# A change to a kernel

A Trainium2 kernel in Tile. Each change is traced through the code before it is run; then its result is given, and at the end why.

## The inputs

From the reference program:

~~~python
D_MODEL = 1024
BATCH = 1
SEQ = 256
DEPTH = 2
HEAD_DIM = 64
H_GDN = (3 * D_MODEL) // (8 * HEAD_DIM)
H_MOBA = D_MODEL // (4 * HEAD_DIM)
H_MLSTM = D_MODEL // HEAD_DIM - H_GDN - H_MOBA
W_GDN = H_GDN * HEAD_DIM
W_MOBA = H_MOBA * HEAD_DIM
W_MLSTM = H_MLSTM * HEAD_DIM
MIX_WIDTH = W_GDN + W_MOBA + W_MLSTM
CONV_WIDTH = 4
GDN_CHUNK = 64
MLSTM_CHUNK = 64
MOBA_BLOCK = 256
MOBA_TOPK = 3
MOBA_Q_BLOCK = 128
D_FF = 2816
N_SUB = 3
ALPHA = (2 * DEPTH) ** 0.25
BETA_INIT = (8 * DEPTH) ** -0.25
ADA_INIT = 0.1
LN_EPS = 1e-5
NORM_EPS = 1e-6
IN_SIZES = [3 * W_GDN, H_GDN, H_GDN, W_GDN,
            3 * W_MOBA,
            2 * W_MLSTM, W_MLSTM, H_MLSTM, H_MLSTM, W_MLSTM]
IN_SPLITS = [int(s) for s in np.cumsum(IN_SIZES)[:-1]]
D_IN = int(sum(IN_SIZES))
N_MEM = 256
DA_HEADS = 4
DA_HEAD_DIM = 64
DA_V_DIM = 2 * DA_HEAD_DIM
DA_WIDTH = DA_HEADS * DA_V_DIM
HG_HEADS = 4
HG_DK = 128
HG_DV = 128
HG_WIDTH = HG_HEADS * HG_DV
HG_CHUNK = 64
HG_MIN_FORGET = 1e-20
def setup_inputs(seed=0):
    out = dict(first_inputs(seed))
    for name, value in second_inputs(seed + 1).items():
        if name != "x":
            out[name + "_2"] = value
    return out
def setup_inputs(seed=0):
    import zlib
    import numpy as np
    out = dict(_drawn_inputs(seed))
    spreads = {}
    factors = {'gdn_norm': 25.454,
     'mlstm_i_bias': 64.0,
     'mlstm_norm': 7.145,
     'da_lambda_2': 3.352,
     'da_norm_g_2': 21.668,
     'hg_lb_fwd_2': 8.0,
     'hg_lb_bwd_2': 23.265,
     'hg_norm_g_2': 29.475,
     'conv_b_2': 6.688,
     'mem_2': 2.938,
     'w_mem_kv_2': 2.975}
    for name, (base, spread) in spreads.items():
        noise = np.random.default_rng([zlib.crc32(name.encode()), seed]).standard_normal(out[name].shape)
        drawn = base * np.exp(spread * noise) if base else spread * noise
        out[name] = __import__('jax').numpy.asarray(drawn.astype(out[name].dtype))
    for name, factor in factors.items():
        out[name] = (out[name] * factor).astype(out[name].dtype)
    return out
~~~

## The kernel

This version passes the check below. Parts that the changes do not touch are left out, as marked.

~~~python
import itertools
import math
from contextlib import ExitStack, nullcontext
import numpy as np
import concourse.bass as bass
import concourse.tile as tile
from concourse import mybir
F32 = mybir.dt.float32
F32R = mybir.dt.float32r
U8 = mybir.dt.uint8
AF = mybir.ActivationFunctionType
ALU = mybir.AluOpType
AX = mybir.AxisListType
PSUM = bass.MemoryType.PSUM
P = 128
D = 1024
S = 256
KT = D // P
DFF = 2816
NG = DFF // 256
CH = 2048
GW = 384 + 24
ALPHA = 4 ** 0.25
LN_EPS = 1e-5
NORM_EPS = 1e-6
# ... lines 26 to 30 left out
def _small(i):
    out = []
    for l in range(2):
# ... lines 34 to 39 left out
        out.append((f"gnorm{l}", _fcols(np.tile(i["gdn_norm"][l], 2))))
# ... lines 41 to 96 left out
def _win1(w):
# ... lines 98 to 102 left out
    first = np.ascontiguousarray(_chunks_cols(w[:, gates], GW)[0].reshape(P, 2, -1).transpose(1, 0, 2))
# ... lines 104 to 106 left out
    last = _chunks_cols(t[:, n:n + P], P)[0]
# ... lines 108 to 126 left out
ADA = [i + j for i in range(8) for j in (0, 8)] + list(range(16, 24))
# ... lines 128 to 130 left out
def _win2(w):
    c = lambda n, t, m=1: np.arange(n * 512 + t * P, n * 512 + (t + m) * P)
    ff, fb, q, hi, hg, dq, dk, dv, mx = 4, 5, 3, 6, 7, 0, 1, 2, 8
# ... lines 134 to 188 left out
    for _ in weaver(tasks, width):
        pass
class Chunk:
    def __init__(self, net, n, ring):
        self.net, self.raw, self.half, self.ring, self.parts = net, [], n // 2, ring, []
    def hi(self, late=False):
        t, m = self.ring.parts.tile([P, CH // 2], F32R, tag="hi", name="hi"), self.half
        self.net.pin(self.net.nc.scalar.copy(t[:, :m], self.raw[len(self.parts)]), late)
        self.parts.append((t,))
    def lo(self, late=False):
        i, m = [len(p) for p in self.parts].index(1), self.half
        (h,) = self.parts[i]
        t = self.ring.parts.tile([P, CH // 2], F32R, tag="lo", name="lo")
        self.net.pin(self.net.nc.vector.tensor_tensor(out=t[:, :m], in0=self.raw[i], in1=h[:, :m].bitcast(F32), op=ALU.subtract), late)
        self.parts[i] = (h, t)
    def split(self):
        self.hi()
        self.lo()
# ... lines 207 to 209 left out
class Down:
    def __init__(self, net, y, n):
        self.net, self.y, self.n, self.i = net, y, n, 0
        self.kept = []
    def add(self, c, hh, hl):
        i, n = self.i, self.n
        self.i += 1
        self.kept.append((i, c, hh, hl))
# ... lines 218 to 220 left out
        elif i == n - 1:
# ... lines 222 to 226 left out
    def part(self, t, columns):
        mm = self.net.nc.tensor.matmul
        for i, c, hh, hl in self.kept:
            for kk in range(2):
                h, l = (x[kk][:, t * P:(t + 1) * P] for x in (hh, hl))
                w = [(self.y[2 * t + j], *c(kk * D + j * 512, 512)) for j in columns]
                for y, wh, _ in w:
                    mm(y, h, wh, start=i == 0 and kk == 0, stop=False)
                for y, _, wl in w:
                    mm(y, h, wl, start=False, stop=False)
# ... lines 237 to 248 stand in the diff
    def __init__(self, ctx, tc, a, soff, off):
        self.tc, self.nc, self.a = tc, tc.nc, a
        self.soff, self.off = soff, off
        self.where = {}
        nc = tc.nc
        ent = ctx.enter_context
        self.const = ent(tc.tile_pool(name="const", bufs=1))
        self.ring = Ring(tc, ent, "main", 3, 5)
        self.xp = ent(tc.tile_pool(name="xp", bufs=1))
        self.rp = ent(tc.tile_pool(name="rp", bufs=1))
        self.r = ent(tc.tile_pool(name="xap", bufs=1)).tile([P, 2, D], F32, name="res")
        self.rows_made = []
        self.tmp = ent(tc.tile_pool(name="tmp", bufs=2))
        self.adap = ent(tc.tile_pool(name="adap", bufs=2))
        self.dram = ent(tc.tile_pool(name="kvd", bufs=1, space=bass.MemoryType.DRAM))
        self.kv, self.kv_todo = {}, [(l, n) for l in range(2) for n in range(4)]
# ... lines 265 to 271 stand in the diff
    def load_small(self):
        nc, small, src = self.nc, self.small, self.a["small"]
# ... lines 274 to 286 left out
    def constants(self, pool, j):
        nc = self.nc
        for kind, dt in (("consts", F32), ("masks", U8), ("sels", F32R)):
# ... lines 290 to 297 left out
            else:
                with self.tc.tile_pool(name="mskf", bufs=1) if j == 2 else nullcontext(self.rp) as tmp:
                    f = tmp.tile([P, CH] if j < 2 else [P, n], F32, name="mskf", tag="r")[:m, :n]
# ... lines 301 to 304 left out
    def cs(self, name):
        return self.where[name]
    mk = cs
    def sel(self, f):
        return self.cs("sel")[:, 10 - 2 * f:10 - 2 * f + P]
# ... lines 310 to 316 stand in the diff
        ring = ring or self.ring
        c, t = Chunk(self, n, ring), self.load(src, n, ring)
        c.raw = [t[:, :n // 2], t[:, n // 2:n]]
        return c
    def chunk(self, src, n=CH, ring=None):
        c = self.begin(src, n, ring)
        c.split()
        c.split()
        return c
    def ahead(self, srcs, first, beside):
        self.first = cs = [self.begin(*src) for src in srcs]
        do = [iter((c.hi, c.lo, c.hi, c.lo)) for c in cs]
        for i in first:
            next(do[i])()
        self.todo = {k: [next(do[i]) for i in v] for k, v in beside.items()}
    def between(self, step):
        for do in self.todo.pop(step, ()):
            do(late=True)
    def pin(self, i, late=True):
        if late:
            self.tc.keep_in_program_order(i)
    def mm3(self, out, wh, wl, xh, xl, start, stop):
        mm = self.nc.tensor.matmul
        mm(out, wh, xh, start=start, stop=False)
        mm(out, wl, xh, start=False, stop=False)
        mm(out, wh, xl, start=False, stop=stop)
    def load_c(self, pool):
        nc, a = self.nc, self.a
        self.cb = pool.tile([P, D], F32, name="cb")
        c, one = self.cb[:1], self.temp("sq")[:1, :P]
        nc.sync.dma_start(c, a["c"][0:1, :])
        nc.vector.memset(one, 1.0)
        for j in range(2):
# ... lines 350 to 370 stand in the diff
        b = self.sm(f"ada_b{l}")[:, s * 24:(s + 1) * 24]
        v = nc.vector
        if part == 0:
            v.tensor_tensor(out=acc[:, 0:16], in0=acc[:, 0:16], in1=b[:, 0:16], op=ALU.add)
            v.tensor_scalar(out=acc[:, 8:16], in0=acc[:, 8:16], scalar1=1.0, scalar2=None, op0=ALU.add)
        else:
            f = 1.0 if s == 1 else 0.5
            v.tensor_tensor(out=acc[:, 16:24], in0=acc[:, 16:24], in1=b[:, 16:24], op=ALU.add)
            v.tensor_scalar(out=acc[:, 16:24], in0=acc[:, 16:24], scalar1=1.0, scalar2=f, op0=ALU.add, op1=ALU.mult)
        return acc
    def new_x(self):
        return [self.xp.tile([P, KT, S], F32R, tag=t, name=t) for t in ("xh", "xl")]
    def make_xf(self, f, src, A, B, xh, xl, between=lambda: None):
        nc = self.nc
        t = self.temp("xm")
        to = lambda t: self.pin(nc.scalar.activation(out=t, in_=src[:, f], func=AF.Identity, scale=A[:, f:f + 1], bias=B[:, f:f + 1]))
# ... lines 387 to 389 left out
        self.pin(nc.vector.tensor_tensor(out=xl[:, f], in0=t, in1=xh[:, f].bitcast(F32), op=ALU.subtract))
    def start(self, c1, w, ada):
# ... lines 392 to 394 left out
        r = self.rp.tile([P, KT, S], F32, tag="r", name="r")
        xh, xl = self.new_x()
        with ExitStack() as ctx:
            ring = Ring(self.tc, ctx.enter_context, "s", 4, 6)
# ... lines 399 to 405 stand in the diff
                    nc.sync.dma_start(r[:, f:f + 2].rearrange("p k s -> p (k s)"), a["xT"][:, f * S:(f + 2) * S])
                c = self.begin(w[f], ring=ring)
                mod, b = self.ada_out[0, 0], self.sm("ada_b0")
                pair = mod[:, f:f + 9:8]
                self.pin(v.tensor_tensor(out=pair, in0=pair, in1=b[:, f:f + 9:8], op=ALU.add))
                self.pin(v.tensor_scalar(out=mod[:, 8 + f:9 + f], in0=mod[:, 8 + f:9 + f], scalar1=1.0, scalar2=None, op0=ALU.add))
                c.hi(True)
                def rest():
                    c.lo(True)
                    c.hi(True)
                    c.lo(True)
# ... lines 417 to 423 stand in the diff
        self.pin(self.nc.scalar.copy(hi, src), late)
        self.nc.vector.tensor_tensor(out=lo, in0=src, in1=hi.bitcast(F32), op=ALU.subtract)
    def first_products(self, pw, xh, xl, also=lambda k: None):
        w = lambda i, k: [(pw[i], n, *self.first[i](k * 256 + n * P, P)) for n in range(2)]
        last = len(pw) - 1
        for k in range(KT):
            also(k)
            self.products_k(k, sum((w(i, k) for i in range(last)), []), xh, xl)
            if k < KT // 2:
                self.products_k(k, w(last, k), xh, xl)
        for k in range(KT // 2, KT):
            self.products_k(k, w(last, k), xh, xl)
    def products_k(self, k, w, xh, xl):
# ... lines 437 to 441 left out
        for p, n, wh, wl in w:
            mm(p[:, n * S:(n + 1) * S], wh, xl[:, k], start=False, stop=k == KT - 1 and n == 1)
    def ffn(self, wa, wb, xh, xl, conv, extra, fill, gate, made=()):
        nc = self.nc
# ... lines 446 to 452 stand in the diff
            up = lambda g: [self.chunk(wa[n]) for n in range(max(2 * g, ready), 2 * g + 2) if n < 2 * NG]
            for g in range(NG):
                if g < len(made):
                    pab = made[g]
                elif g == 0:
# ... lines 458 to 460 left out
                else:
                    pab = pab[2:] if g == 1 and not made else []
                    pab += [pwt() for _ in cs]
                    for c, pw in zip(cs, pab[-len(cs):]):
                        for n in range(2):
                            self.gemm_b(pw, c, xh, xl, n)
                cs = up(g + 1)
# ... lines 468 to 475 stand in the diff
                    for n in range(2):
                        self.conv3(conv, h[:, n * S:(n + 1) * S], pab[0][:, n * S:(n + 1) * S], 2 * g + n)
# ... lines 478 to 483 left out
                self.split(h, hh, hl)
                held.append((self.begin(wb[g], ring=ring if g or not made else None), *((t[:, :S], t[:, S:]) for t in (hh, hl))))
                if g >= len(made) // 2 - 1:
                    for c, *_ in held:
                        for _ in range(2):
                            c.hi(bool(made) and g < len(made) or conv is not None and g == 0)
                            c.lo(conv is not None and g == 0)
                extra(g, side)
                if gate is not None and g == NG - 3:
                    gate = self.row(gate, F.tile([P, D], F32, bufs=1, tag="gate", name="gate"))
                if fill and g == 3:
                    mem = self.memory(side, *(F.tile([P, KT, S], F32R, bufs=1, tag=t, name=t) for t in ("memh", "meml")))
# ... lines 496 to 504 stand in the diff
            cs = [(l, n, self.chunk(self.a[f"wkv{l}"][n])) for l, n in self.kv_todo[:k]]
            del self.kv_todo[:k]
            halves = itertools.chain(*(self.kv_chunk(F, l, n, c, *mem, pwt, out) for l, n, c in cs))
            def run(k=None):
                for _ in itertools.islice(halves, k):
                    pass
            return run
        return begin
    def kv_chunk(self, F, l, n, c, mmh, mml, pwt, out):
        pw = pwt()
        for j in range(4):
# ... lines 516 to 518 left out
            else:
                self.gemm_a(pw, c, mmh, mml, 256, ts=(j // 2,), ks=ks)
# ... lines 521 to 527 left out
    def conv3(self, l, out, ps, f):
# ... lines 529 to 531 left out
        nc.scalar.activation(out=out, in_=ps, func=AF.Identity, scale=w[1], bias=self.sm(f"cb{l}")[:, f:f + 1])
        nc.vector.scalar_tensor_tensor(out=out[:, 1:], in0=ps[:, :S - 1], scalar=w[0], in1=out[:, 1:], op0=ALU.mult, op1=ALU.add)
        nc.vector.scalar_tensor_tensor(out=out[:, :S - 1], in0=ps[:, 1:], scalar=w[2], in1=out[:, :S - 1], op0=ALU.mult, op1=ALU.add)
    def table(self, name):
        if self.loaded != name:
            with self.tc.issue_after(self.silu.ins):
                self.tc.keep_in_program_order(self.nc.scalar.preload_act_table_set(name))
        self.loaded = None
    def temp(self, name, dt=F32):
        return self.tmp.tile([P, S], dt, bufs={"sq": 3, "xm": 4}.get(name, 1), tag=name, name=name)
    def row(self, cols, out):
        d = self.dram.tile([1, D], F32, name=f"row{len(self.rows_made)}")
        self.rows_made.append(d)
# ... lines 545 to 547 left out
    def rows(self, j):
        t = self.rp.tile([P, 2 * D], F32, tag="r", name="rows")
        self.nc.sync.dma_start(t, self.a["rows"][j:j + 1, :].partition_broadcast(P))
# ... lines 551 to 570 stand in the diff
            bn = self.stats()
# ... lines 572 to 608 stand in the diff
    def norm(self, y, gate, banks, fill, A, B, first=0, again=None):
        nc = self.nc
        self.normal(y, gate, again)
        self.between(-1)
        xh, xl = self.new_x()
        def each(f, p):
            t = self.temp("xm")
            a, b = A[:, f:f + 1], B[:, f:f + 1]
            nc.scalar.activation(out=xh[:, f], in_=p, func=AF.Identity, scale=a, bias=b)
            if f % 2 == 0:
                nc.vector.tensor_scalar(out=t, in0=p, scalar1=a, scalar2=b, op0=ALU.mult, op1=ALU.add)
            else:
                nc.scalar.activation(out=t, in_=p, func=AF.Identity, scale=a, bias=b)
            nc.vector.tensor_tensor(out=xl[:, f], in0=t, in1=xh[:, f].bitcast(F32), op=ALU.subtract)
            self.between(f)
        self.feature_major(banks, fill, first, each)
        return xh, xl
    def residual(self, rows):
        v = self.nc.vector
        for t in range(2):
            r = self.r[:, t]
            if rows is None:
                self.pin(v.tensor_scalar(out=r, in0=r, scalar1=ALPHA, scalar2=None, op0=ALU.mult))
                continue
            self.pin(v.scalar_tensor_tensor(out=r, in0=r, scalar=ALPHA, in1=rows[0], op0=ALU.mult, op1=ALU.mult))
            self.pin(v.scalar_tensor_tensor(out=r, in0=rows[1], scalar=ALPHA, in1=r, op0=ALU.mult, op1=ALU.add))
# ... lines 635 to 641 left out
    def gemm_b(self, pw, c, xh, xl, n, width=256, ks=range(KT)):
        for k in ks:
            self.mm3(pw[:, n * S:(n + 1) * S], *c(k * width + n * P, P), xh[:, k], xl[:, k], k == 0, k == KT - 1)
    def gemm_a(self, pw, c, xh, xl, width, ts=(0, 1), ks=range(KT)):
# ... lines 646 to 654 left out
    def rsqrt(self, src, scale, eps, last=False):
# ... lines 656 to 666 left out
        hi, lo = (self.temp(k, F32R)[:p, :n] for k in ("s1", "s2"))
# ... lines 668 to 675 left out
    def spread(self, out, sel, parts):
        for i, p in enumerate(parts):
            self.nc.tensor.matmul(out, sel, p, start=i == 0, stop=i == 1)
    def conv_silu(self, ps, taps, nf, f, dst, apart=None):
# ... lines 680 to 682 left out
        nc.scalar.activation(out=t, in_=ps, func=AF.Copy, scale=w(3))
# ... lines 684 to 692 left out
    def mixer1(self, l, xh, xl, extra, keep, gate):
        nc, a = self.nc, self.a
        v, sc, mm = nc.vector, nc.scalar, nc.tensor.matmul
        cs = self.cs
        with ExitStack() as ctx:
            M = ctx.enter_context(self.tc.tile_pool(name="m1", bufs=1, reuse_waits="tile"))
            W = ctx.enter_context(self.tc.tile_pool(name="m1v", bufs=2, reuse_waits="tile"))
            py = lambda: self.psy.tile([P, 512], F32, tag="y", name="py")
# ... lines 701 to 707 stand in the diff
            pg, pw0 = [pwt(), pwt()], pz()
            for k in range(KT):
                wh, wl = (ga, gb)[k // 4](k % 4 * GW, GW)
                for t in range(2):
                    ah, al = xh[:, k, t * P:(t + 1) * P], xl[:, k, t * P:(t + 1) * P]
                    for i, (x, w) in enumerate(((ah, wh), (ah, wl), (al, wh))):
                        mm(pg[t][:, :GW], x, w, start=k == 0 and i == 0, stop=k == KT - 1 and i == 2)
                self.products_k(k, [(pw0, n, *c0(k * 256 + n * P, P)) for n in range(2)], xh, xl)
            self.table("natural_log_exp_and_others")
            G = M.tile([P, 2, 24], F32, tag="G", name="G")
            bias = self.sm(f"gbias{l}")
            for t in range(2):
                v.tensor_tensor(out=G[:, t, 0:18], in0=pg[t][:, 384:402], in1=bias, op=ALU.add)
# ... lines 721 to 731 left out
            sc.activation(out=s0, in_=s0, func=AF.Exp, scale=-1.0)
# ... lines 733 to 741 left out
            gl = M.tile([P, 2, 12], F32, tag="gl", name="gl")
# ... lines 743 to 745 left out
            nb = M.tile([P, 2, 6], F32, tag="nb", name="nb")
# ... lines 747 to 760 left out
            def feature_tile(f, ps):
# ... lines 762 to 766 left out
                elif f < 8:
                    sc.copy(bq[:, f - 6], ps)
                elif f < 10:
                    for j, r in enumerate(HALVES):
                        sc.copy(bk[2 * (f - 8) + j][r], ps[r])
                elif f < 13:
                    self.conv_silu(ps, self.sm(f"gconv{l}"), 9, f - 4, vf[:, f - 10])
                elif f < 16:
                    self.conv_silu(ps, self.sm(f"mconv{l}"), 6, f - 13, mq[:, f - 13])
                elif f < 19:
                    self.conv_silu(ps, self.sm(f"mconv{l}"), 6, f - 13, self.temp("xm"), mk[2 * (f - 16):2 * (f - 16) + 2])
                elif f < 22:
                    sc.activation(out=zo[:, f - 16], in_=ps, func=AF.Tanh, scale=0.5)
                else:
                    t = zo[:, f - 22]
                    sc.activation(out=t, in_=ps, func=AF.Tanh, scale=0.5)
                    v.scalar_tensor_tensor(out=t, in0=t, scalar=1.0, in1=ps, op0=ALU.add, op1=ALU.mult)
            def tiles(n, c):
                if n == 0:
                    pw = pw0
                else:
                    pw = pz() if n == 1 else pwt()
                    for j in range(2):
                        self.gemm_b(pw, c, xh, xl, j)
                        if j == 0:
# ... lines 792 to 798 stand in the diff
                pw = pwt()
                for t in range(2):
                    self.gemm_a(pw, c, xh, xl, 256, ts=(t,))
# ... lines 802 to 810 left out
            def products():
                win = lambda n: (a[f"win{l}"][n],)
                todo = [(tiles, n, win(n)) for n in range(5)] + [(tokens, 12, win(12))]
                todo += [(tiles, n, win(n)) for n in range(5, 12)]
                todo += [(odd, None, (a[f"win_odd{l}"], KT * P))] + [(None, None, (a[f"wout{l}"][0],))]
                cs = [None]
                for i, (do, n, _) in enumerate(todo[:-1]):
                    cs.append(self.chunk(*todo[i + 1][2]))
                    yield from do(n, cs[i])
                cs_out.append(cs[-1])
# ... lines 821 to 823 left out
            def more(n):
                nonlocal done
                for _ in range(n):
# ... lines 827 to 829 left out
            def beside(chain, every):
                for i, _ in enumerate(chain):
                    if i % every == every - 1:
                        more(1)
            upto(1)
            L = M.tile([P, 6, 384], F32, tag="L", name="L")
# ... lines 836 to 844 stand in the diff
                mm(d[:, 256:384], cs("gt"), R[:, 256:384], start=False, stop=True)
                sc.activation(out=L[:, h], in_=d[:, 0:384], func=AF.Exp)
# ... lines 847 to 849 left out
            keep()
            upto(6)
            self.gdn_norm_qk(pss, qk, gk, py)
            for n in range(3):
                more(1)
                for h in (2 * n, 2 * n + 1):
                    self.gdn_scores(h, gk[h], qk[:, 3 + h // 2], L, An, nb, py)
                lw = L[:, 2 * n:2 * n + 2]
                for b in (0, 256):
                    v.tensor_tensor(out=lw[:, :, b:b + P], in0=lw[:, :, b:b + P], in1=cs("le")[:, None, :].to_broadcast([P, 2, P]), op=ALU.mult)
            DT = M.tile([P, 12, P], F32, tag="DT", name="DT")
            D = self.rp.tile([P, 12, P], F32, tag="r", name="D")
            heads = [self.moba_head(h, W, bq[:, h // 2], bk[h], vb, pz, bq[:, h // 2]) for h in range(4)]
            beside(weaver([self.gdn_invert(i0, W, An, D, DT, py) for i0 in (0, 4, 8)] + heads, 5), 2)
            upto(15)
            for f in range(3):
                p = py()
                for b in range(2):
                    nc.tensor.transpose(p[:, b * P:(b + 1) * P], vf[:, f, b * P:(b + 1) * P], cs("ident"))
# ... lines 869 to 877 left out
            early, late = self.new_x(), [M.tile([P, 3, S], F32R, tag=t, name="mhl") for t in ("vf", "gv")]
            upto(27)
            gate = self.row(gate, self.rp.tile([P, CH], F32, tag="r", name="gate")[:, :CH // 2])
# ... lines 881 to 892 left out
            hi, lo = ([e[:, f] for f in OUT1[:5]] + [t[:, f] for f in range(3)] for e, t in zip(early, late))
# ... lines 894 to 903 left out
    def gdn_norm_qk(self, pss, qk, gk, py):
        rs = self.rsqrt(pss[:, :S], 1.0, NORM_EPS)
# ... lines 906 to 925 left out
    def gdn_invert(self, i0, W, An, D, DT, py):
        nc = self.nc
        v, sc, mm = nc.vector, nc.scalar, nc.tensor.matmul
        at = lambda i: An[:, i // 2, (i % 2) * 256:(i % 2) * 256 + P]
        D, DT = D[:, i0:i0 + 4], DT[:, i0:i0 + 4]
# ... lines 931 to 959 left out
    def gdn_finish(self, l, M, W2, An, At, DT, gv, be, qk, py):
        nc = self.nc
        v, sc, mm = nc.vector, nc.scalar, nc.tensor.matmul
# ... lines 963 to 965 left out
        lo, hi = slice(0, 64), slice(64, 128)
# ... lines 967 to 1005 left out
        rs = self.rsqrt(ss[:, :S], 1.0 / 64, NORM_EPS)
# ... lines 1007 to 1015 left out
            nc.tensor.transpose(t[:, b * P:(b + 1) * P], p_sb[:, b * P:(b + 1) * P], self.cs("ident"))
# ... lines 1017 to 1023 left out
    def masked_max(self, out, p, mx):
        for t, (x, y) in enumerate(((0, 128), (128, 384))):
            self.nc.vector.tensor_tensor_reduce(out=out[:, x:y], in0=p[:, x:y], in1=self.cs("neg")[:, 128:] if t == 0 else self.cs("neg"),
                                                scale=1.0, scalar=-3e38, op0=ALU.add, op1=ALU.max, accum_out=mx[:, t:t + 1])
# ... lines 1028 to 1031 left out
    def moba_head(self, h, W, q, k, vb, pz, out):
        nc = self.nc
        v, sc = nc.vector, nc.scalar
# ... lines 1035 to 1041 left out
        for t, (x, y) in enumerate(((0, 128), (128, 384))):
            sc.activation(out=s[:, x:y], in_=s[:, x:y], func=AF.Exp, scale=0.125, bias=mx[:, t:t + 1], accum_out=mx[:, 2 + t:3 + t])
        v.reciprocal(out=mx[:, 2:4], in_=mx[:, 2:4])
        for t, (x, y) in enumerate(((0, 128), (128, 384))):
            sc.activation(out=s[:, x:y], in_=s[:, x:y], func=AF.Copy, scale=mx[:, 2 + t:3 + t])
        yield
        yield from self.probs_out(W, s, h, vb, pz, out)
    def mlstm_sums(self, M, gl, py):
        mm, cs = self.nc.tensor.matmul, self.cs
        lf = gl[:, :, 6:12]
        p = py()
        mm(p[:, 0:6], cs("le"), lf[:, 0], start=True, stop=True)
        mm(p[:, 6:12], cs("ones"), lf[:, 0], start=True, stop=False)
        mm(p[:, 6:12], cs("le"), lf[:, 1], start=False, stop=True)
# ... lines 1056 to 1058 left out
    def mlstm_head(self, h, W, G, gl, nbt, q, k, vc, pz, out):
        nc = self.nc
        v, sc, mm = nc.vector, nc.scalar, nc.tensor.matmul
        cs = self.cs
        lf = gl[:, :, 6:12]
        ip = G[:, :, 12:18]
# ... lines 1065 to 1073 stand in the diff
        mm(d[:, 128:256], cs("ones"), R[:, 0:128], start=False, stop=True)
        e = W.tile([P, 512], F32, bufs=3, tag="U", name="e")[:, :384]
# ... lines 1076 to 1079 left out
        for t, (x, y) in enumerate(((0, 128), (128, 384))):
            sc.activation(out=e[:, x:y], in_=e[:, x:y], func=AF.Exp, bias=mx[:, t:t + 1])
        sc.activation(out=mx[:, 2:4], in_=mx[:, 0:2], func=AF.Exp)
        p = pz()
        self.scores(q, k, p)
        for t, (x, y) in enumerate(((0, 128), (128, 384))):
            v.tensor_tensor_reduce(out=e[:, x:y], in0=p[:, x:y], in1=e[:, x:y], scale=0.125, scalar=0.0, op0=ALU.mult, op1=ALU.add,
                                   accum_out=mx[:, 4 + t:5 + t])
# ... lines 1088 to 1094 left out
    def mlstm_norm(self, l, W2, mq, zo, py):
        nc = self.nc
        v, sc, mm = nc.vector, nc.scalar, nc.tensor.matmul
        cs = self.cs
# ... lines 1099 to 1109 left out
        rs = self.rsqrt(ss[:, :S], 1.0 / 64, NORM_EPS, True)
# ... lines 1111 to 1141 left out
        self.pin(nc.scalar.activation(out=self.sin, in_=ang, func=AF.Sin))
        self.pin(nc.scalar.activation(out=self.cos, in_=k, func=AF.Sin))
    def lower_bounds(self, pool, l):
        nc = self.nc
        v, sc = nc.vector, nc.scalar
# ... lines 1147 to 1169 left out
        self.pin(sc.activation(out=lam[:, 0:2], in_=lam[:, 0:2], func=AF.Exp))
# ... lines 1171 to 1175 left out
    def mixer2(self, l, xh, xl, keep, pool):
        nc, a = self.nc, self.a
        v, sc, mm = nc.vector, nc.scalar, nc.tensor.matmul
        cs = self.cs
        with ExitStack() as ctx:
            M = ctx.enter_context(self.tc.tile_pool(name="m2", bufs=1, reuse_waits="tile"))
            W = ctx.enter_context(self.tc.tile_pool(name="m2v", bufs=2, reuse_waits="tile"))
# ... lines 1183 to 1191 left out
            gate = M.tile([P, 4, S], F32, tag="gate", name="gate")
# ... lines 1193 to 1223 left out
            def hgrn_in(hp, part):
                if part == 0:
                    hpair[hp] = [M.tile([P, 2, 2, S], F32, tag=t, name=t) for t in ("F", "XQ", "XK")]
                    hpair[hp].append(W.tile([P, 2, S], F32, bufs=1, tag="hq", name="hq"))
# ... lines 1228 to 1304 left out
        v, sc, mm = nc.vector, nc.scalar, nc.tensor.matmul
# ... lines 1306 to 1352 left out
    def rms_heads(self, W, o4, gain, scale, py):
        nc = self.nc
        v, sc, mm = nc.vector, nc.scalar, nc.tensor.matmul
# ... lines 1356 to 1360 left out
        rs = self.rsqrt(ss[:, :S], scale, NORM_EPS, True)
# ... lines 1362 to 1380 left out
                nc.tensor.transpose(t[:, b * S + tt * P:b * S + (tt + 1) * P], pr[tt][:, b * P:(b + 1) * P], self.cs("ident"))
# ... lines 1382 to 1388 left out
    def diff_head(self, h, dq, dk, dv, lam, W, pz, dst):
        nc = self.nc
        v, sc, mm = nc.vector, nc.scalar, nc.tensor.matmul
# ... lines 1392 to 1397 left out
        for c, p in enumerate(ps):
# ... lines 1399 to 1402 left out
            for t in range(2):
                sc.activation(out=e[:, t * S:(t + 1) * S], in_=p[:, t * S:(t + 1) * S], func=AF.Exp, scale=0.125, bias=m[:, t:t + 1],
                              accum_out=mx[:, 4 + 2 * c + t:5 + 2 * c + t])
# ... lines 1406 to 1409 left out
        pr = []
# ... lines 1411 to 1418 left out
    def mem_head(self, h, mq, mk, mv, hi, lo, W, pz):
        nc = self.nc
        v, sc, mm = nc.vector, nc.scalar, nc.tensor.matmul
        scale = 128 ** -0.5
# ... lines 1423 to 1430 left out
        for t in range(2):
            sc.activation(out=e[:, t * S:(t + 1) * S], in_=p[:, t * S:(t + 1) * S], func=AF.Exp, scale=scale, bias=mx[:, t:t + 1],
                          accum_out=mx[:, 2 + t:3 + t])
# ... lines 1434 to 1438 left out
        self.split(o[:, :S], hi, lo)
    def dump(self, y, g, b, out):
        nc = self.nc
        self.normal(y, None)
        o = self.rp.tile([P, KT, S], F32, tag="r", name="o")
        def each(f, p):
            if f % 2 == 0:
                nc.scalar.activation(out=o[:, f], in_=p, func=AF.Identity, scale=g[:, f:f + 1], bias=b[:, f:f + 1])
# ... lines 1447 to 1450 left out
def program(tc, a, soff, off):
    nc = tc.nc
    with ExitStack() as ctx:
# ... lines 1454 to 1474 stand in the diff
        win2 = lambda l: [(a[f"win2{l}"][i],) for i in range(3)]
        wup = lambda l: [(a[f"wup{l}"][i],) for i in range(3)]
        ph = ExitStack()
        n.psum(ph, "wwwwyyyy")
        xh, xl, small = n.start(c1, a["w13_00"], ada)
        rows = None
        def rest():
            nc.sync.dma_start(n.r, a["xr"])
# ... lines 1483 to 1495 stand in the diff
            return n.ffn(wa, wb, xh, xl, conv, beside, key in fills, gate, made)
        def keep():
            n.residual(rows)
        for l in range(2):
            for s in range(3):
                last = (l, s) == (1, 2)
                mod = n.ada_out[l, s]
                with ph:
# ... lines 1504 to 1512 stand in the diff
                        again = n.rows(5)
                        more = fill(2)
                        n.ahead(win2(0), *TIGHT)
                        xh, xl = n.norm(y, gate, "ywww", more, n.sm("lnig"), n.sm("lnib"), 4, again)
                        rows = n.rows(6)
                    else:
# ... lines 1519 to 1521 left out
                        n.ahead(*((w13(l, 1), *TIGHT) if s == 1 else (win1(l), *GATES) if s == 0 else (w13(1, 0), *ROOM)))
                        xh, xl = n.norm(y, gate, "yyyy" if s == 2 else "yyww", more, *nxt)
                        rows = n.rows(3 * l + s)
                    next(run, None)
                ph = ExitStack()
        first.close()
        c2 = ctx.enter_context(tc.tile_pool(name="c2", bufs=1))
        n.constants(c2, 2)
        for l in range(2):
            with ExitStack() as ph:
                n.psum(ph, "zzzyywww")
                y = n.mixer2(l, xh, xl, keep, c2)
                n.ahead(wup(l), *TIGHT)
                xh, xl = n.norm(y, None, "yyww", no_fill(0), n.sm(f"lnag{l}"), n.sm(f"lnab{l}"))
                rows = n.rows(7 + 2 * l)
            with ExitStack() as ph:
                n.psum(ph, "wwwwyyyy")
                run = ffn(a[f"wup{l}"], a[f"wdn{l}"], l, lambda ring: None, (2 + l, 1))
                y, _, fill = next(run)
# ... lines 1541 to 1561 left out
~~~

## The check

Each version is built for the chip and then run in the instruction-level simulator with its race detector on. The run must end, and the outputs must be finite and agree with the reference within bounds. A version can fail by a data race, a semaphore race, a deadlock, NaN or inf, wrong values, a read of memory that it has not written, or a refusal by the build. The simulator fills memory that was never written with NaN and refuses most reads of bytes that still belong to an earlier tile. Tile gives a tile its slot at its first write; tiles of one tag take their slots in the order in which the code first writes them, while other ready work may be reordered; a deadlock over slots is found when the kernel is built.

## Change 1, to the kernel above

~~~diff
--- before.py
+++ after.py
@@ -237,12 +237,13 @@
                 for y, wh, _ in w:
                     mm(y, l, wh, start=False, stop=i == self.n - 1 and kk == 1)
 ROOM = (0, 0, 1), {-1: (1, 2, 2), 2: (0,), 3: (0, 1), 4: (1,), 7: (2, 2)}
-TIGHT = (0,), {-1: (0, 1, 1), 0: (2,), 1: (2,), 2: (0,), 3: (0, 1), 4: (1,), 7: (2, 2)}
+TIGHT = (0, 0), {-1: (1, 1), 0: (2,), 1: (2,), 2: (0,), 3: (0, 1), 4: (1,), 7: (2, 2)}
 GATES = (0, 0, 1), {-1: (1, 0), 0: (0,), 2: (2,), 3: (2, 1), 4: (1,), 6: (2, 2)}
 def no_fill(k):
     return lambda k=None: None
 class Ring:
-    def __init__(self, tc, enter, name, raw, parts):
+    def __init__(self, tc, enter, name, raw, parts, size=CH):
+        self.size = size
         self.raw = enter(tc.tile_pool(name="raw" + name, bufs=raw, reuse_waits="tile"))
         self.parts = enter(tc.tile_pool(name="hi" + name, bufs=parts, reuse_waits="tile")) if parts else None
 class Net:
@@ -265,7 +266,7 @@
         ns = sum(v[1] for v in soff.values())
         self.small = self.const.tile([P, ns], F32, name="small")
         self.ada_out = {}
-        self.first, self.todo, self.lag, self.loaded = [], {}, 0, None
+        self.first, self.todo, self.loaded = [], {}, None
     def psum(self, ctx, order):
         for n in dict.fromkeys(order):
             setattr(self, "ps" + n, ctx.enter_context(self.tc.tile_pool(name="ps" + n, bufs=order.count(n), space=PSUM, reuse_waits="tile")))
@@ -310,7 +311,8 @@
     def selt(self, f):
         return self.cs("selt")[:, f * P:(f + 1) * P]
     def load(self, src, n=CH, ring=None):
-        t = (ring or self.ring).raw.tile([P, CH], F32, tag="raw", name="raw")
+        ring = ring or self.ring
+        t = ring.raw.tile([P, ring.size], F32, tag="raw", name="raw")
         self.nc.sync.dma_start(t[:, :n], src)
         return t
     def begin(self, src, n=CH, ring=None):
@@ -350,21 +352,19 @@
             p = self.psw.tile([P, 512], F32, tag="w", name="pw")
             nc.tensor.matmul(p, one, c[:, j * 512:(j + 1) * 512], start=True, stop=True)
             nc.scalar.activation(out=self.cb[:, j * 512:(j + 1) * 512], in_=p, func=AF.Silu)
-    def ada_chunk(self, l, n, ring=None, late=False):
-        nc = self.nc
+    def ada_begin(self, l, n, j, ring=None):
         s = n // 12
-        if n % 12 == 0:
+        if n % 12 == 0 and j == 0:
             self.ada_out[l, s] = self.adap.tile([P, 24], F32, tag="ada", bufs=4, name="ada")
+        return l, n, j, self.load(self.a[f"ada{l}"][n][:, j * D:(j + 1) * D], D, ring)
+    def ada_tile(self, l, n, j, t):
+        s = n // 12
+        f = ADA[(n % 12) * 2 + j]
         acc = self.ada_out[l, s]
-        t = self.load(self.a[f"ada{l}"][n], ring=ring)
-        for j in range(2):
-            f = ADA[(n % 12) * 2 + j]
-            pr = self.tc.cur_priority
-            self.tc.cur_priority = pr + self.lag
-            i = nc.vector.tensor_tensor_reduce(out=t[:, j * D:(j + 1) * D], in0=t[:, j * D:(j + 1) * D], in1=self.cb, scale=1.0,
-                                               scalar=0.0, op0=ALU.mult, op1=ALU.add, accum_out=acc[:, f:f + 1])
-            self.tc.cur_priority = pr
-            self.pin(i, late)
+        self.pin(self.nc.vector.tensor_tensor_reduce(out=t[:, :D], in0=t[:, :D], in1=self.cb, scale=1.0, scalar=0.0, op0=ALU.mult,
+                                                     op1=ALU.add, accum_out=acc[:, f:f + 1]))
+        if j == 1 and (n % 12 == 11 or n % 12 == 7 and (l, s) != (0, 0)):
+            self.ada_done(l, s, n % 12 == 11)
     def ada_done(self, l, s, part):
         nc = self.nc
         acc = self.ada_out[l, s]
@@ -399,7 +399,7 @@
             self.load_c(c1)
             pws = [p.tile([P, 512], F32, tag=t, name="pw") for p, t in ((self.psy, "y"), (self.psw, "w")) for _ in range(4)]
             for f in range(KT):
-                ada(1, None, True)
+                ada()
                 if f == 0:
                     next(small)
                 if f % 2 == 0:
@@ -417,7 +417,6 @@
                 self.make_xf(f, r, mod[:, 8:16], mod[:, 0:8], xh, xl, rest)
                 for i in (0, 4):
                     self.products_k(f, [(pws[j], n, *c(j * 256 + n * P, P)) for j in range(i, i + 4) for n in range(2)], xh, xl)
-        self.lag = 150
         self.first = [pws[i:i + 2] for i in range(0, 8, 2)]
         return xh, xl, small
     def split(self, src, hi, lo, late=False):
@@ -446,7 +445,7 @@
         with ExitStack() as ctx:
             F = ctx.enter_context(self.tc.tile_pool(name="ffn", bufs=2, reuse_waits="tile"))
             ring = Ring(self.tc, ctx.enter_context, "2", 1, 4)
-            side = Ring(self.tc, ctx.enter_context, "3", 1, 0)
+            side = Ring(self.tc, ctx.enter_context, "3", 2, 0, CH // 2)
             pwt = lambda: self.psw.tile([P, 512], F32, tag="w", name="pw")
             held = []
             ready = 2 * len(made)
@@ -468,8 +467,10 @@
                 if g == len(made) // 2:
                     y = [self.psy.tile([P, 512], F32, tag="y", name="y") for _ in range(4)]
                     down = Down(self, y, NG)
+                extra(g, side, False)
                 while held and g >= len(made) // 2:
                     down.add(*held.pop(0))
+                extra(g, side, False)
                 h = F.tile([P, 512], F32, tag="h", name="h")
                 if conv is not None:
                     u = F.tile([P, 512], F32, tag="cu", name="cu")
@@ -496,9 +497,11 @@
             down.add(*held.pop())
             yield y, gate, self.filler(mem, F, pwt) if fill else no_fill
     def memory(self, ring, hi, lo):
-        m = self.load(self.a["memT"], ring=ring).rearrange("p (k s) -> p k s", k=KT)
-        for k in range(0, KT, 2):
-            self.split(m[:, k:k + 2], hi[:, k:k + 2], lo[:, k:k + 2], True)
+        n = (ring or self.ring).size // S
+        for h in range(0, KT, n):
+            m = self.load(self.a["memT"][:, h * S:(h + n) * S], n * S, ring).rearrange("p (k s) -> p k s", s=S)
+            for k in range(0, n, 2):
+                self.split(m[:, k:k + 2], hi[:, h + k:h + k + 2], lo[:, h + k:h + k + 2], True)
         return hi, lo
     def filler(self, mem, F, pwt, out=dict(bufs=1, tag="kvo")):
         def begin(k):
@@ -551,20 +554,20 @@
         return t[:, :D], t[:, D:]
     def deviation(self, bn):
         nc = self.nc
-        v = nc.vector
+        v, pin = nc.vector, self.pin
         s = self.adap.tile([P, 8], F32, bufs=2, tag="dev", name="dev")
         mean, var, x, y, rs, nb = (s[:, i:i + 1] for i in range(6))
-        v.bn_aggr(out=s[:, 0:2], in_=bn)
+        pin(v.bn_aggr(out=s[:, 0:2], in_=bn))
         nc.scalar.activation(out=y, in_=var, func=AF.Abs_reciprocal_sqrt, bias=self.cs("eps"))
-        v.tensor_scalar(out=x, in0=var, scalar1=LN_EPS, scalar2=-0.5, op0=ALU.add, op1=ALU.mult)
-        v.scalar_tensor_tensor(out=x, in0=x, scalar=y, in1=y, op0=ALU.mult, op1=ALU.mult)
-        v.scalar_tensor_tensor(out=rs, in0=x, scalar=1.5, in1=y, op0=ALU.add, op1=ALU.mult)
-        v.scalar_tensor_tensor(out=nb, in0=mean, scalar=-1.0, in1=rs, op0=ALU.mult, op1=ALU.mult)
+        pin(v.tensor_scalar(out=x, in0=var, scalar1=LN_EPS, scalar2=-0.5, op0=ALU.add, op1=ALU.mult))
+        pin(v.scalar_tensor_tensor(out=x, in0=x, scalar=y, in1=y, op0=ALU.mult, op1=ALU.mult))
+        pin(v.scalar_tensor_tensor(out=rs, in0=x, scalar=1.5, in1=y, op0=ALU.add, op1=ALU.mult))
+        pin(v.scalar_tensor_tensor(out=nb, in0=mean, scalar=-1.0, in1=rs, op0=ALU.mult, op1=ALU.mult))
         return mean, rs, nb
     def stats(self):
         return self.adap.tile([P, 2, 6], F32, bufs=2, tag="bn", name="bn")
     def normal(self, y, gate, again=None):
-        v, sc = self.nc.vector, self.nc.scalar
+        v, sc, pin = self.nc.vector, self.nc.scalar, self.pin
         self.table(RSQRT)
         for t in range(2):
             r = self.r[:, t]
@@ -572,37 +575,36 @@
             for j in range(2):
                 c, p = slice(j * 512, (j + 1) * 512), y[2 * t + j]
                 if gate is not None:
-                    v.tensor_tensor(out=p, in0=p, in1=gate[:, c], op=ALU.mult)
-                v.tensor_tensor(out=r[:, c], in0=p, in1=r[:, c], op=ALU.add)
-                v.bn_stats(out=bn[:, j], in_=r[:, c])
+                    pin(v.tensor_tensor(out=p, in0=p, in1=gate[:, c], op=ALU.mult))
+                pin(v.tensor_tensor(out=r[:, c], in0=p, in1=r[:, c], op=ALU.add))
+                pin(v.bn_stats(out=bn[:, j], in_=r[:, c]))
             mean, rs, nb = self.deviation(bn)
             if again is not None:
                 bn = self.stats()
                 for j in range(2):
                     c = slice(j * 512, (j + 1) * 512)
-                    v.scalar_tensor_tensor(out=r[:, c], in0=r[:, c], scalar=mean, in1=again[0][:, c], op0=ALU.subtract, op1=ALU.mult)
-                    v.scalar_tensor_tensor(out=r[:, c], in0=r[:, c], scalar=rs, in1=again[1][:, c], op0=ALU.mult, op1=ALU.add)
-                    v.bn_stats(out=bn[:, j], in_=r[:, c])
+                    pin(v.scalar_tensor_tensor(out=r[:, c], in0=r[:, c], scalar=mean, in1=again[0][:, c], op0=ALU.subtract, op1=ALU.mult))
+                    pin(v.scalar_tensor_tensor(out=r[:, c], in0=r[:, c], scalar=rs, in1=again[1][:, c], op0=ALU.mult, op1=ALU.add))
+                    pin(v.bn_stats(out=bn[:, j], in_=r[:, c]))
                 mean, rs, nb = self.deviation(bn)
             for j in range(4):
                 x = r[:, j * 256:(j + 1) * 256]
-                if j % 2 == 0:
-                    v.tensor_scalar(out=x, in0=x, scalar1=mean, scalar2=rs, op0=ALU.subtract, op1=ALU.mult)
-                else:
+                if t == 1 and j % 2 == 0:
+                    pin(v.tensor_scalar(out=x, in0=x, scalar1=mean, scalar2=rs, op0=ALU.subtract, op1=ALU.mult))
+                elif t == 1:
                     sc.activation(out=x, in_=x, func=AF.Identity, scale=rs, bias=nb)
+            if t == 0:
+                sc.activation(out=r, in_=r, func=AF.Identity, scale=rs, bias=nb)
     def feature_major(self, banks, fill, first, each):
         fill(first)
         ps = [getattr(self, "ps" + k).tile([P, 512], F32, tag=k, name="pt") for k in banks]
         def flip(t, f):
             self.nc.tensor.transpose(ps[f // 2][:, f % 2 * S + t * P:f % 2 * S + (t + 1) * P], self.r[:, t, f * P:(f + 1) * P],
                                      self.cs("ident"))
-        for f in range(KT // 2):
-            flip(0, f)
         fill(3)
-        for f in range(KT // 2, KT):
-            flip(0, f)
-        for f in range(KT):
-            flip(1, f)
+        for t in range(2):
+            for f in range(KT):
+                flip(t, f)
         fill()
         for f in range(KT):
             each(f, ps[f // 2][:, f % 2 * S:(f % 2 + 1) * S])
@@ -701,7 +703,7 @@
             pz = lambda: self.psz.tile([P, 512], F32, tag="z", name="pz")
             pwt = lambda: self.psw.tile([P, 512], F32, tag="w", name="pw")
             zo = M.tile([P, 6, S], F32, tag="zo", name="zo")
-            side = Ring(self.tc, ctx.enter_context, "3", 1, 0)
+            side = Ring(self.tc, ctx.enter_context, "3", 2, 0, CH // 2)
             vc = M.tile([P, 2, 384], F32, tag="vc", name="vc")
             vb = M.tile([P, 2, 256], F32, tag="vb", name="vb")
             ga, c0, gb = self.first
@@ -792,7 +794,7 @@
                             yield
                 for j in range(2):
                     feature_tile(2 * n + j, pw[:, j * S:(j + 1) * S])
-                if n > 2:
+                if n > 0:
                     extra(side)
                 yield
             def tokens(n, c):
@@ -836,9 +838,9 @@
             An = M.tile([P, 6, 384], F32, tag="An", name="An")
             for h in range(6):
                 R = W.tile([P, 384], F32, tag="R", name="R")
-                v.tensor_scalar(out=R[:, 0:128], in0=cs("le"), scalar1=gl[:, 0, h:h + 1], scalar2=None, op0=ALU.mult)
-                v.tensor_copy(R[:, 128:256], gl[:, 0, h:h + 1].to_broadcast([P, P]))
-                v.tensor_scalar(out=R[:, 256:384], in0=cs("le"), scalar1=gl[:, 1, h:h + 1], scalar2=None, op0=ALU.mult)
+                sc.activation(out=R[:, 0:128], in_=cs("le"), func=AF.Copy, scale=gl[:, 0, h:h + 1])
+                sc.activation(out=R[:, 128:256], in_=cs("ones"), func=AF.Copy, scale=gl[:, 0, h:h + 1])
+                sc.activation(out=R[:, 256:384], in_=cs("le"), func=AF.Copy, scale=gl[:, 1, h:h + 1])
                 d = py()
                 mm(d[:, 0:256], cs("gt"), R[:, 0:256], start=True, stop=False)
                 mm(d[:, 128:256], cs("ones"), R[:, 256:384], start=False, stop=False)
@@ -1065,9 +1067,9 @@
         R = W.tile([P, 384], F32, tag="R", name="R")
         for b in range(2):
             x = b * 256
-            v.tensor_scalar(out=R[:, x:x + P], in0=cs("ident"), scalar1=ip[:, b, h:h + 1], scalar2=None, op0=ALU.mult)
+            sc.activation(out=R[:, x:x + P], in_=cs("ident"), func=AF.Copy, scale=ip[:, b, h:h + 1])
             v.scalar_tensor_tensor(out=R[:, x:x + P], in0=cs("gt"), scalar=lf[:, b, h:h + 1], in1=R[:, x:x + P], op0=ALU.mult, op1=ALU.add)
-        v.tensor_copy(R[:, 128:256], lf[:, 1, h:h + 1].to_broadcast([P, P]))
+        sc.activation(out=R[:, 128:256], in_=cs("ones"), func=AF.Copy, scale=lf[:, 1, h:h + 1])
         d = pz()
         mm(d[:, 0:128], cs("le"), R[:, 0:128], start=True, stop=False)
         mm(d[:, 128:384], cs("le"), R[:, 128:384], start=False, stop=False)
@@ -1454,21 +1456,26 @@
         n = Net(ctx, tc, a, soff, off)
         first = ExitStack()
         c1 = first.enter_context(tc.tile_pool(name="c1", bufs=1))
-        todo = [(l, s, c) for l in range(2) for s in range(3) for c in range(12)]
-        def ada(k, ring=None, late=False):
-            for _ in range(k):
-                l, s, c = todo.pop(0)
-                n.ada_chunk(l, s * 12 + c, ring, late)
-                if c == 11 or c == 7 and (l, s) != (0, 0):
-                    n.ada_done(l, s, c == 11)
+        todo = [(l, n, j) for l in range(2) for n in range(36) for j in range(2)]
+        coming = []
+        def ada():
+            ts = [n.ada_begin(*todo.pop(0)) for _ in range(2)]
+            for t in ts:
+                n.ada_tile(*t)
         def steps(total, count):
             left = [total, count]
-            def call(ring=None):
+            def call(ring=None, last=False):
                 if left[1] > 0:
                     k = -(-left[0] // left[1])
                     left[0] -= k
                     left[1] -= 1
-                    ada(k, ring, left[1] == count - 1)
+                    for _ in range(k):
+                        if len(coming) == 2:
+                            n.ada_tile(*coming.pop(0))
+                        coming.append(n.ada_begin(*todo.pop(0), ring))
+                else:
+                    while coming:
+                        n.ada_tile(*coming.pop(0))
             return call
         w13 = lambda l, j: [(a[f"w13_{l}{j}"][i],) for i in range(3)]
         win1 = lambda l: [(a[f"win_gate{l}"][0], 4 * GW), (a[f"win{l}"][0],), (a[f"win_gate{l}"][1], 4 * GW)]
@@ -1483,13 +1490,13 @@
             n.constants(n.const, 0)
             next(small)
             n.constants(c1, 1)
-        share = {(0, 0): 12, (0, 1): 12, (0, 2): 16, (1, 0): 14, (1, 1): 6, (1, 2): 4}
+        share = {(0, 0): 32, (0, 1): 16, (0, 2): 40, (1, 0): 32, (1, 1): 0, (1, 2): 8}
         fills = {(0, 0), (0, 2), (1, 0), (1, 2), (2, 1)}
         def ffn(wa, wb, conv, extra, key, gate=None, made=()):
-            def beside(i, ring):
-                if i == len(made) // 2 and made:
+            def beside(i, ring, end=True):
+                if end and i == len(made) // 2 and made:
                     rest()
-                if i == 1 + len(made) // 2:
+                if end and i == 1 + len(made) // 2:
                     keep()
                 if i > 0:
                     extra(ring)
@@ -1504,9 +1511,9 @@
                     if (l, s) != (0, 0):
                         n.psum(ph, "zzzyyyww" if s == 1 else "wwwwyyyy")
                     if s == 1:
-                        run = n.mixer1(l, xh, xl, steps(share[l, s], 9), keep, mod[:, 16:24])
+                        run = n.mixer1(l, xh, xl, steps(share[l, s], 10), keep, mod[:, 16:24])
                     else:
-                        run = ffn(a[f"w13_{l}{s // 2}"], a[f"w2_{l}{s // 2}"], None, steps(share[l, s], 9), (l, s), mod[:, 16:24],
+                        run = ffn(a[f"w13_{l}{s // 2}"], a[f"w2_{l}{s // 2}"], None, steps(share[l, s], 27), (l, s), mod[:, 16:24],
                                   n.first if (l, s) == (0, 0) else ())
                     y, gate, fill = next(run)
                     if last:
~~~

### Trace

1. The diff, in order.
- `TIGHT`: one `lo` of chunk 0 moves from step -1 into `first`. Tags `hi`/`lo` of the main ring.
- `Ring` gains `size`; `load` allocates `[P, ring.size]`. Tag `raw`.
- `lag` goes from `Net` and `start`.
- `ada_chunk` becomes `ada_begin` (half a chunk loaded, 1024 columns) and `ada_tile` (pinned reduce into `acc[:, f:f+1]`, then perhaps `ada_done`). Tag `ada`, 4 bufs.
- `start` calls `ada()`.
- `ffn`: `side` has 2 slots of 1024; two more calls `extra(g, side, False)` per trip.
- `memory` loads in pieces of `ring.size`.
- `deviation`, `normal`: pins; row block 0 is normalised by one ScalarE op.
- `feature_major`: the first four flips now come after `fill(3)`.
- `mixer1`: `side` resized, `extra` from `n > 0`, three copies into `R` go to ScalarE; `mlstm_head` likewise.
- `program`: `todo` in halves, list `coming`, new `steps`, new `share`, counts 10 and 27.

2. `TIGHT`. Write order before: c0.hi | c0.lo, c1.hi, c1.lo. After: c0.hi, c0.lo | c1.hi, c1.lo. The order is the same, and each chunk still has four steps (chunk 0: 2 in `first`, one at 2, one at 3; chunk 1: two at -1, then 3, 4; chunk 2: 0, 1, 7, 7). Closed by that count.

3. Ring sizes. `side` was 1 x 2048 x 4 = 8192 bytes per partition; now 2 x 1024 x 4 = 8192. No growth. `ada_begin` asks for D = 1024 columns, which fits both ring sizes. Source `[n][:, j*D:(j+1)*D]` matches the old halves `t[:, j*D:(j+1)*D]`.

4. `memory`: with `side`, n = 1024 // 256 = 4; h = 0, 4; k = 0, 2. It writes blocks 0..7 of `hi` and `lo` and reads `memT` columns 0..2047. Complete cover.

5. Does `memory` at g = 3 deadlock on the two `side` slots? At that point `coming` can hold two loaded halves, so its load must wait for the reduce of `coming[0]`, which the code writes later. That reduce needs only its own already loaded tile, `cb` and `acc`; it reads nothing from `memory`. Other ready work may be reordered, so the reduce can be placed first and free the slot. A cycle would need the pinned reduce to be held behind the unpinned VectorE subtract of `split`, which depends on the memory load. The body of `keep_in_program_order` is not printed and the Trainium skill does not say; a residual risk, not a finding.

6. `normal`. For t = 0, `sc.activation(out=r, in_=r, func=AF.Identity, scale=rs, bias=nb)` computes rs*r + nb with nb = -mean*rs, over all 1024 columns. For t = 1 the four 256-wide pieces go as before. The values are equal, and the pins change order alone. In `feature_major` the flips still cover t = 0, 1 and f = 0..7, all before `each`.

7. ScalarE copies into `R`. `Copy` of `le`, `ones` and `ident` with a `[P, 1]` `scale`: the Trainium skill's ScalarE page gives func(scale * in + bias), scale as an immediate or a per-partition pointer. `ones` times g is the broadcast that `tensor_copy` made. `Copy` with a pointer scale already occurs in `moba_head`. All operands are in SBUF. Closed.

8. Totals. `todo` has 2 x 36 x 2 = 144 halves. `start` takes 8 x 2 = 16. Shares: 32 + 16 + 40 + 32 + 0 + 8 = 128. The sum is 144, so nothing is left over and `pop` never fails.

9. Which halves fall where? Each (l, s) owns 24 halves, the last 8 of them columns 16..23 (the gate). Cumulative ends: start 16, (0,0) 48, (0,1) 64, (0,2) 104, (1,0) 136, (1,1) 136, (1,2) 144.
- (0,0): its gate is 16..23, taken in its own ffn.
- (0,1): 24..47, all in (0,0).
- (0,2): 48..63 in (0,1), gate 64..71 in its own ffn.
- (1,0): 72..95 and (1,1): 96..119, early enough.
- (1,2): 120..135 in (1,0), gate 136..143 in its own ffn.
So three ffns complete their own gate while running.

10. When is the gate read? `if gate is not None and g == NG - 3:` gives g = 8, after `extra(g, side)` of the same trip. `beside` calls `extra(ring)` only for i > 0, three times a trip, so trips 1..8 make 24 calls before that read.

11. (0,0): `steps(32, 27)`. k = 2 for the first five calls (32/27, 30/26, 28/25, 26/24, 24/23), then 22/22 gives 1. After 24 calls 10 + 19 = 29 halves are begun and 27 reduced. The gate needs the first 8, and `ada_done` runs with the eighth. Closed. (0,2): `steps(40, 27)` has 2 for 13 calls and then 1, 37 begun and 35 reduced by then. Closed.

12. (1,1): `steps(0, 10)` gives k = 0. `coming` is already empty: in (1,0) the 28th call, first of g = 10, takes the `else` branch and drains. (0,1): `steps(16, 10)` with calls at n = 1..11; the 11th drains.

13. (1,2): `steps(8, 27)`. k = ceil(8/27) = 1, then 7/26, 6/25 ... 1/20, each 1. The eighth call is the second of g = 3. From the ninth, left = [0, 19] and k = 0. A half is reduced only inside `for _ in range(k)` when `len(coming) == 2`, or in the `else` branch. Eight halves begun therefore leave six reduced: columns 16..21. Halves 142 and 143 stay in `coming`.

14. Does a later call drain them before g = 8's read? The `else` needs `left[1] == 0`, reached after 27 calls, at the end of g = 9; the drain is call 28, first of g = 10. At the read, 24 calls are done and left[1] = 3. So the reduces into columns 22 and 23, and `ada_done(1, 2, True)` (bias add, then (x + 1) * 0.5 on 16:24), come after `self.row(gate, ...)` in the code.

15. What does `row` read? Its argument is `mod[:, 16:24]` and its output is `[P, D]`, so eight columns of 128 make up the 1024 values; the DMA lines are left out. Columns 22 and 23 of this `ada` tile have no earlier write: `start` is long past, and halves 120..135 fill columns 0..15 only. Tile tracks dependencies in program order, so the later reduces wait for this read rather than the read for them. With `bufs=4`, tile (1,2) is the sixth and takes the slot of (0,1), so those bytes hold that earlier tile's data. The simulator refuses such a read. Even if it were let through, columns 16..21 would lack bias and factor.

16. Forecast. The early gate read in the last ffn is certain on every schedule, since it follows from program order and from `steps(8, 27)` leaving two halves in `coming`. The slot wait in step 5 would appear sooner, at build, but rests on an unprinted rule. The version is expected to stop on a read of columns 22 and 23 that were not written for this tile.

Verdict before the run: it reads memory that it has not written, or goes out of bounds (chance of passing: 5 in 100).

### Result

The version read memory that it had not written, or went out of bounds.

~~~text
RuntimeError: Attempt to read data for sbuf tensor ada_7621 (id: 959) accessed memory that's potentially conflicting with
  - ada_808 (line 358, 
~~~

## Trying a fix

Steps 13 to 15 found it: ada_7621 is likely tile (1,2), ada_808 the earlier tile in its slot; line 358 is the message's for ada_808. Halves 142 and 143 wait in `coming` because draining follows the call count. It must begin once `left[0]` is zero.

~~~diff
--- before.py
+++ after.py
@@ -1466,5 +1466,5 @@
             left = [total, count]
             def call(ring=None, last=False):
-                if left[1] > 0:
+                if left[0] > 0:
                     k = -(-left[0] // left[1])
                     left[0] -= k
~~~

In (1,2) the eighth call empties the share, so the ninth, third of g = 3, reduces both waiting halves and runs `ada_done` before the memory load and the read at g = 8. Shares 32, 16 and 40 still reach zero on calls 27, 10 and 27, so their drains stay put. Space is unchanged. The remaining risk is a fault behind this late read, or a pinned reduce reordering the last ffn. Chance of passing: 86 in 100.

The patched version passed the check.

The run confirms that draining once `left[0]` is zero closes the refused read and that no other fault shows in the simulator; the patched version was not run on a chip. The patch changes what the calls do in (1,2) alone, the one phase whose share ends before its count of calls while halves wait, so the refused read belongs to that phase; which (l, s) `ada_808` served stays unproven. The patch cures the fault and keeps the pending list. It gives up some delay: both waiting halves of the last ffn are reduced in its ninth call. A drain placed before `self.row(gate, ...)` would also serve.

## Why change 1 failed

The rule comes from the stated check, which refuses most reads of bytes that still belong to an earlier tile, and from program order: a reduce written after the gate read cannot supply it. Before the change `ada_chunk` loaded and reduced a chunk in the same call, so nothing was pending when the share ran out.

A chip would be harmed: by program order the read comes first, so it takes stale columns 22 and 23, and columns 16 to 21 lack bias and factor.

The trace in hindsight. Steps 13 and 14 decided it, and the recount agrees with both. Step 9's totals also recount correctly. Step 5's doubt rested on the unprinted body of `keep_in_program_order`; the first result settles it for the build, since the run got as far as a refused read, and the patched version passed. Step 15 rested on left-out DMA lines in `row` and on the sixth tile taking the slot of the second. The message confirms a conflict with an earlier `ada` tile but does not say which (l, s) it served.

To carry over. When a change delays work through a pending list, count for each phase, the one with the smallest share too, which call empties the list, and compare that call with the first read of the results.
